# A change to a kernel

A Trainium2 kernel in raw Bass. Each change is traced through the code before it is run; then its result is given, and at the end why.

## The inputs

From the reference program:

~~~python
D_MODEL = 1024
BATCH = 1
SEQ = 256
DEPTH = 2
MLA_HEADS = 4
MLA_NOPE = 128
MLA_ROPE = 64
MLA_V = 128
MLA_Q_RANK = 384
MLA_KV_RANK = 256
ROPE_THETA = 10000.0
DIFF_HEADS = 4
DIFF_QK = 64
DIFF_V = 2 * DIFF_QK
MIX_WIDTH = MLA_HEADS * MLA_V + DIFF_HEADS * DIFF_V
IN_SIZES = (MLA_Q_RANK, MLA_KV_RANK, MLA_ROPE,
            DIFF_HEADS * 2 * DIFF_QK, DIFF_HEADS * 2 * DIFF_QK, DIFF_HEADS * DIFF_V)
IN_COLS = MLA_Q_RANK + MLA_KV_RANK + MLA_ROPE + 3 * DIFF_HEADS * 2 * DIFF_QK
NUM_BUCKETS = 32
MAX_DISTANCE = 128
D_FF_DENSE = 2816
N_EXPERTS = 8
TOP_K = 2
D_FF_EXPERT = 3584
N_DENSE = (DEPTH + 1) // 2
N_MOE = DEPTH // 2
DN_ALPHA = (2 * DEPTH) ** 0.25
DN_BETA = (8 * DEPTH) ** -0.25
BLOCK_Q = 128
PLE_DIM = 256
N_EVEN = (DEPTH + 1) // 2
N_ODD = DEPTH // 2
RG_WIDTH = 512
RG_BLOCKS = 8
RG_BLOCK = RG_WIDTH // RG_BLOCKS
RG_CONV = 4
RG_C = 8.0
ML_HEADS = 4
ML_HEAD_DIM = 128
ML_WIDTH = ML_HEADS * ML_HEAD_DIM
ML_CONV = 4
ML_CHUNK = 64
AT_HEADS = 16
def setup_inputs(seed=0):
    out = dict(first_inputs(seed))
    for name, value in second_inputs(seed + 1).items():
        if name != "x":
            out[name + "_2"] = value
    return out
def setup_inputs(seed=0):
    import zlib
    import numpy as np
    out = dict(_drawn_inputs(seed))
    spreads = {}
    factors = {'mla_q_norm': 8.0,
     'mla_kv_norm': 8.0,
     'diff_lambda': 2.745,
     'diff_norm': 6.262,
     'norm_ple_2': 5.795,
     'rg_b_a_2': 8.0,
     'rg_b_x_2': 8.0,
     'ml_conv_b_2': 7.6,
     'at_q_norm_2': 8.0,
     'at_k_norm_2': 8.0,
     'at_sinks_2': 52.279,
     'ff_conv_b_2': 4.494}
    for name, (base, spread) in spreads.items():
        noise = np.random.default_rng([zlib.crc32(name.encode()), seed]).standard_normal(out[name].shape)
        drawn = base * np.exp(spread * noise) if base else spread * noise
        out[name] = __import__('jax').numpy.asarray(drawn.astype(out[name].dtype))
    for name, factor in factors.items():
        out[name] = (out[name] * factor).astype(out[name].dtype)
    return out
~~~

## The kernel

This version passes the check below. Parts that the changes do not touch are left out, as marked.

~~~python
import math
from contextlib import ExitStack
import numpy as np
import concourse.bass as bass
from concourse import mybir
ALU = mybir.AluOpType
ACT = mybir.ActivationFunctionType
F = mybir.dt.float32
I32 = mybir.dt.int32
FR = mybir.dt.float32r
AX = mybir.AxisListType.X
MUL, ADD, SUB, MAX, MIN = ALU.mult, ALU.add, ALU.subtract, ALU.max, ALU.min
P = 128
CAP = 128
NP = 256 // CAP
NS = 3
NX = 4
# ... lines 18 to 31 left out
def offsets(table):
    at, out = 0, {}
# ... lines 34 to 49 left out
    put("iota", np.tile(np.arange(256), (P, 1)))
# ... lines 51 to 88 left out
    def tick(self, *names):
        self.n += self.step
        self.name(*names)
        return self.sem, self.step
# ... lines 93 to 95 left out
    def of(self, name):
        return self.sem, (self.known.get(name, self.step) if self.draft else self.known[name])
    def last(self):
        return self.sem, self.n
# ... lines 100 to 103 left out
    def add(self, name, src, shape, by="cols", ring=NS):
# ... lines 105 to 184 left out
def build(nc, d, out):
    known, draft = {}, bass.Bass()
    dd = {name: draft.dram_tensor(f"d_{name}", x.shape, x.dtype, kind="Internal").ap() for name, x in d.items()}
    for nc_, d_, out_ in ((draft, dd, draft.dram_tensor("d_out", out.shape, F, kind="Internal").ap()), (nc, d, out)):
        with ExitStack() as ctx:
            program(nc_, ctx, d_, out_, known, nc_ is draft)
class Side:
    def __init__(self, sig, tag, w, slots):
        self.pe, self.act, self.dve, self.pool = (sig(f"{x}_done{tag}") for x in ("pe", "act", "dve", "pool"))
        self.w_hi, self.w_lo = sig(f"w_hi{tag}"), sig(f"w_lo{tag}")
        self.landed = [sig(f"w_landed{tag}{i}", 16) for i in range(slots)]
        self.w = w
        self.hi_at = self.lo_at = self.dma_at = 0
def program(nc, ctx, d, out, known, draft):
    T, V, A, G, Y = nc.tensor, nc.vector, nc.scalar, nc.gpsimd, nc.sync
    def sb(name, shape, dt=F):
        return ctx.enter_context(nc.sbuf_tensor(name, shape, dt))
    def sig(name, step=1):
        return Sig(ctx.enter_context(nc.semaphore(name)), step, known.setdefault(name, {}), draft)
    coff, cn = offsets(CONSTS)
    soff, sn = offsets(SMALLS)
    CT = sb("consts", [P, cn])
    SM = sb("smalls", [P, sn])
    X = sb("X", [P, 2, 1024])
    XT = sb("XT", [P, 8, 256])
    LG = sb("LG", [P, 2, 1024])
    RAW = sb("raw", [P, NS, 2048])
    WH = sb("wh", [P, NU, 1024], FR)
    WL = sb("wl", [P, NU, 1024], FR)
    XH = sb("xh", [P, 8, 256], FR)
    XL = sb("xl", [P, 8, 256], FR)
    YH = sb("yh", [P, 5, 256], FR)
    YL = sb("yl", [P, 5, 256], FR)
    Tz = sb("Tz", [P, 4, 256])
    CS = sb("CS", [P, 2, 256])
    SC = sb("SC", [P, 1024])
    AR = sb("arena", [P, AREA])
# ... lines 222 to 227 stand in the diff
    YHf = YH[:, 0:4, :].rearrange("p a b -> p (a b)")
    YLf = YL[:, 0:4, :].rearrange("p a b -> p (a b)")
    main = Side(sig, "", all_loads(d), NS + NX)
    more = Side(sig, "_again", again_loads(d), NS + NX)
    pe, act, dve, pool = main.pe, main.act, main.dve, main.pool
# ... lines 233 to 238 stand in the diff
        return CT[:, o:o + n]
    def S(name):
        o, n = soff[name]
        return SM[:, o:o + n]
    ident, ones = C("ident"), C("ones")[:, 0:128]
    def ar(o, *shape):
        n = int(np.prod(shape))
        assert o + n <= AREA
        w = AR[:, o:o + n]
        if len(shape) == 2:
            return w.rearrange("p (a b) -> p a b", a=shape[0])
        return w
    def flat(x):
        return x.rearrange("p a b -> p (a b)")
# ... lines 253 to 263 left out
        by, emptied[b] = emptied[b], []
# ... lines 265 to 289 left out
        _, (a, b), by, _, _, _ = s.w.loads[m]
# ... lines 291 to 296 left out
        _, (a, b), by, _, _, _ = s.w.loads[m]
# ... lines 298 to 309 left out
    def hi_to(s, n, end=None):
        while s.hi_at < min(n, len(s.w.units) if end is None else end):
# ... lines 312 to 317 left out
            A.activation(unit(s, i)[0], raw_half(s, i), ACT.Copy).then_inc(*s.w_hi.tick(i))
            s.hi_at += 1
    def lo_to(s, n, end=None):
        while s.lo_at < min(n, len(s.w.units) if end is None else end):
# ... lines 322 to 324 left out
            V.tensor_tensor(lo, raw_half(s, i), hi.bitcast(F), SUB).then_inc(*s.w_lo.tick(i))
# ... lines 326 to 338 left out
        T.matmul(ps, x[0], w[0], start=first, stop=False)
        T.matmul(ps, x[0], w[1], start=False, stop=False)
        return T.matmul(ps, x[1], w[0], start=False, stop=last)
# ... lines 342 to 347 left out
    def act_x(st, c):
        A.activation(XH[:, 2 * c:2 * c + 2, :], XT[:, 2 * c:2 * c + 2, :], ACT.Copy).then_inc(*act.tick(f"{st}.xh{c}"))
    def dve_x(st, c):
        V.wait_ge(*act.of(f"{st}.xh{c}"))
        V.tensor_tensor(XL[:, 2 * c:2 * c + 2, :], XT[:, 2 * c:2 * c + 2, :], XH[:, 2 * c:2 * c + 2, :].bitcast(F),
                        SUB).then_inc(*dve.tick(f"{st}.x{c}"))
# ... lines 354 to 361 left out
    def act_turned(st, ab, t, k, scale, bias):
        o, i, sc = XT[:, k, t * P:(t + 1) * P], pair(ab[t])[:, k * P:(k + 1) * P], scale[:, k:k + 1]
        if bias is None:
            A.activation(o, i, ACT.Copy, scale=sc).then_inc(*act.tick(f"{st}.k{t}"))
        else:
            A.activation(o, i, ACT.Identity, scale=sc, bias=bias[:, k:k + 1]).then_inc(*act.tick(f"{st}.k{t}"))
    def act_keep0(st, ab, scale, bias):
# ... lines 369 to 372 left out
        for b in range(2):
            if b == 0:
                A.wait_ge(*act.last())
            A.activation(XH[:, 4 * b:4 * b + 4, 0:P], XT[:, 4 * b:4 * b + 4, 0:P], ACT.Copy).then_inc(*act.tick(f"{st}.h0"))
    def act_keep1(st, ab, scale, bias):
        def high(c):
            A.activation(XH[:, 2 * c:2 * c + 2, P:256], XT[:, 2 * c:2 * c + 2, P:256], ACT.Copy).then_inc(*act.tick(f"{st}.h1{c}"))
# ... lines 380 to 388 left out
    def dve_keep(st, ab, scale, bias):
# ... lines 390 to 396 left out
        for c in range(4):
            s = slice(2 * c, 2 * c + 2)
            V.wait_ge(*act.of(f"{st}.h1{c}"))
            V.tensor_tensor(XL[:, s, :], XT[:, s, :], XH[:, s, :].bitcast(F), SUB).then_inc(*dve.tick(f"{st}.x{c}"))
    def rsqrt(y, val, x1, hv):
        V.wait_ge(*dve.last())
        V.tensor_scalar(x1.bitcast(I32), val.bitcast(I32), 1, None, ALU.logical_shift_right).then_inc(*dve.tick())
        V.wait_ge(*dve.last())
        V.tensor_scalar(y.bitcast(I32), x1.bitcast(I32), -1.0, float(0x5F3759DF), MUL, ADD).then_inc(*dve.tick())
# ... lines 406 to 426 left out
    def dve_scales(name, i, w, inv_n, eps, at=256):
# ... lines 428 to 441 left out
    def scales_at(w, at=256):
# ... lines 443 to 450 left out
    def dve_soft(st, u, L, bias_ap, scale, ps, W, sink=None):
# ... lines 452 to 460 left out
        V.tensor_reduce(nm, L, AX, MAX, negate=True).then_inc(*dve.tick(f"{st}.m{u}"))
# ... lines 462 to 504 left out
    def dve_ln_z(st, Z, t):
        _, mv, y, _, _, _, _, _ = norm_tiles(t)
        V.tensor_scalar(half(Z, t, 0), half(Z, t, 0), mv[:, 0:1], y, SUB, MUL).then_inc(*dve.tick(f"{st}.z{t}0"))
# ... lines 508 to 510 left out
        A.activation(half(Z, t, 1), half(Z, t, 1), ACT.Identity, scale=y, bias=nb).then_inc(*act.tick(f"{st}.z{t}1"))
    def pool_ln(st, Z, n, when):
        G.wait_ge(*ln_in.of(("ln", n)))
        G.wait_ge(*dve.of(when))
        for t in range(2):
            G.tensor_tensor(X[:, t, :], Z[:, t, :], LG[:, 0, :], MUL).then_inc(*pool.tick())
            G.wait_ge(*pool.last())
            G.tensor_tensor(X[:, t, :], X[:, t, :], LG[:, 1, :], ADD).then_inc(*pool.tick(f"{st}.X{t}"))
    def act_load_ln(n, before):
        l, which = n // 2, n % 2 + 1
# ... lines 521 to 528 left out
        A.activation(half(Z, t, h), half(X, t, h), ACT.Square, scale=1.0 / 32, accum_out=ss[:, h:h + 1]
                     ).then_inc(*act.tick(f"{st}.sq{t}"))
# ... lines 531 to 536 left out
    def act_vector(name, i, dst):
        A.wait_ge(*pe.of(f"{name}.v"))
        A.activation(dst, pair(i), ACT.Copy).then_inc(*act.tick(f"{name}.v"))
    def dve_gain(st, Z, t, b, rows):
        V.tensor_tensor(half(Z, t, b), half(X, t, b), rows[:, b * 512:(b + 1) * 512], MUL).then_inc(*dve.tick(f"{st}.z{t}{b}"))
# ... lines 542 to 549 left out
    def act_rows(st, banks, t, b):
        A.wait_ge(*pe.of(f"{st}.T{t}{b}"))
        A.activation(XH[:, 4 * b:4 * b + 4, t * P:(t + 1) * P], heads(bk(banks[t][b]), 4), ACT.Copy).then_inc(*act.tick(f"{st}.h{t}{b}"))
# ... lines 553 to 557 left out
    def act_mean_square(st, junk, t, b, ready):
        _, _, _, _, _, _, ss, _ = norm_tiles(t)
        A.wait_ge(*dve.of(ready))
        A.activation(junk, half(X, t, b), ACT.Square, scale=1.0 / 32, accum_out=ss[:, b:b + 1]).then_inc(*act.tick(f"{st}.ms"))
# ... lines 562 to 578 left out
    def dve_rows_norm(st, banks, Z, rows, src, ready, early):
        def join(t, b):
            for s, name in ready(t, b):
                V.wait_ge(*s.of(name))
            V.tensor_tensor(half(X, t, b), half(X, t, b), src(t, b), ADD).then_inc(*dve.tick(f"{st}.a{t}{b}"))
# ... lines 584 to 916 left out
    def act_mixer(l):
# ... lines 918 to 998 left out
        for t in range(2):
            A.activation(VM[:, t, :], bk(4 + t), ACT.Copy, scale=scales_at(2)[:, t, 1:2]).then_inc(*act.tick(f"{st}.vM"))
# ... lines 1001 to 1008 left out
        def values(t, b):
            A.wait_ge(*pe.of(f"{st}.aav{t}"))
            A.activation(XH[:, 0:4, t * P:(t + 1) * P], heads(bk(b), 4), ACT.Copy).then_inc(*act.tick(f"{st}.ah{t}"))
# ... lines 1012 to 1020 left out
    def dve_mixer(l, xr):
# ... lines 1022 to 1024 left out
        def maximum(name, pe_name, u, L, ps, scale, mask):
# ... lines 1026 to 1029 left out
            V.tensor_reduce(nm, L, AX, MAX, negate=True).then_inc(*dve.tick(f"{st}.{name}"))
# ... lines 1031 to 1052 left out
        V.wait_ge(*consts_in.of("all"))
# ... lines 1054 to 1062 left out
        V.tensor_tensor(LAM[:, 4:5], LAM[:, 3:4], LAM[:, 2:3], SUB).then_inc(*dve.tick())
# ... lines 1064 to 1067 left out
        V.tensor_copy(flat(DK[:, 0:2, :]), bk(2)).then_inc(*dve.tick(f"{st}.dk0"))
# ... lines 1069 to 1089 left out
        V.tensor_tensor(KRT, bk(6)[:, 256:512], C("cos1"), MUL).then_inc(*dve.tick(f"{st}.krt"))
# ... lines 1091 to 1099 left out
        V.tensor_copy(flat(DPT[1][:, 0:2, :]), bk(0)).then_inc(*dve.tick(f"{st}.dPT1"))
# ... lines 1101 to 1111 left out
        def turned(t):
            V.wait_ge(*act.of(f"{st}.dh{t}"))
            V.scalar_tensor_tensor(XL[:, 4:8, t * P:(t + 1) * P], heads(bk(2 + t), 4), DNL,
                                   XH[:, 4:8, t * P:(t + 1) * P].bitcast(F), MUL, SUB).then_inc(*dve.tick(f"{st}.d{t}"))
# ... lines 1116 to 1119 left out
        V.tensor_tensor(QR, heads(pair(3), 4), C("cos1").unsqueeze(1).to_broadcast([P, 4, 256]), MUL).then_inc(*dve.tick(f"{st}.qR"))
        V.wait_ge(*pe.of(f"{st}.uk"))
        V.wait_ge(*act.of(f"{st}.kr"))
        V.tensor_tensor(KT, heads(pair(0), 4), KS.unsqueeze(1).to_broadcast([P, 4, 256]), MUL).then_inc(*dve.tick(f"{st}.kT"))
# ... lines 1124 to 1131 left out
        def normal(t):
# ... lines 1133 to 1136 left out
            V.tensor_tensor(AE[t], AE[t], r.unsqueeze(2).to_broadcast([P, 4, P * (t + 1)]), MUL).then_inc(*dve.tick(f"{st}.aE{t}"))
# ... lines 1138 to 1145 left out
        def values(t, b):
            V.wait_ge(*act.of(f"{st}.ah{t}"))
            s = slice(t * P, (t + 1) * P)
            V.tensor_tensor(XL[:, 0:4, s], heads(bk(b), 4), XH[:, 0:4, s].bitcast(F), SUB).then_inc(*dve.tick(f"{st}.a{t}"))
        values(0, 6)
        V.wait_ge(*pe.of(f"{st}.aT1"))
        V.tensor_copy(flat(APT[1][:, 0:2, :]), bk(0)).then_inc(*dve.tick(f"{st}.aPT1"))
# ... lines 1153 to 1157 left out
    def pool_bias():
        G.wait_ge(*dve.of("bias.r4"))
        G.dma_start(d["scratch"], R4[0:4, :]).then_inc(*tz_in.tick("r4"))
        base = d["scratch"]
        G.wait_ge(*tz_in.of("r4"))
        G.dma_start(CC, bass.AP(tensor=base.tensor, offset=base.offset, ap=[[1, P], [384, 4], [1, 256]])
                    ).then_inc(*tz_in.tick("tz"))
# ... lines 1165 to 1196 left out
        last = [(j, c) for j in range(nj - tail, nj) for c in range(2)]
# ... lines 1198 to 1217 left out
    def act_hidden_hi(st, j):
# ... lines 1219 to 1222 left out
        A.activation(hh, h, ACT.Copy).then_inc(*act.tick(f"{st}.hh{j}"))
    def dve_hidden(st, j, gu):
        h, q, _, hh, hl = ffn_tiles(j)
        V.wait_ge(*act.of(f"{st}.g{j}"))
        if st != "f0":
            V.tensor_tensor(heads(q, 2), heads(q, 2), RB.unsqueeze(1).to_broadcast([P, 2, 256]), MUL).then_inc(*dve.tick())
# ... lines 1229 to 1232 left out
        V.tensor_tensor(hl, h, hh.bitcast(F), SUB).then_inc(*dve.tick(f"{st}.hl{j}"))
# ... lines 1234 to 1259 left out
    def act_factor(st):
        A.wait_ge(*pe.of(f"{st}.rb"))
        A.activation(RB, bk(0)[:, 0:256], ACT.Copy).then_inc(*act.tick(f"{st}.rb"))
# ... lines 1263 to 1317 left out
    def dve_log1p(dst, e, s, q, steps=()):
# ... lines 1319 to 1326 left out
        yield
        V.tensor_scalar(dst, q, 2.0 / 19, 2.0 / 17, MUL, ADD).then_inc(*dve.tick())
        for n in (15, 13, 11, 9, 7, 5, 3, 1):
# ... lines 1330 to 1333 left out
            if n in steps:
                yield
# ... lines 1336 to 1338 left out
    def act_params():
        A.wait_ge(*dve.of("par.s"))
        A.activation(PW1, PW2, ACT.Exp).then_inc(*act.tick("par.e"))
    def dve_params():
        dve_min_abs(PW2, S("lam"))
        dve.name("par.s")
        V.wait_ge(*act.of("par.e"))
        for _ in dve_log1p(NSP, PW1, PW2, PW3):
            pass
        V.tensor_scalar(PW1, S("lam"), -1.0, 0.0, MUL, MAX).then_inc(*dve.tick())
        V.wait_ge(*dve.last())
# ... lines 1350 to 1355 stand in the diff
        V.tensor_scalar(HBO, S("bin")[:, 20:24], 0.5, None, MUL).then_inc(*dve.tick())
        for n in range(2):
            V.tensor_scalar(DIF[:, 4 * n:4 * n + 4], ident[0:4, 0:4], S("bif")[0:4, n:n + 1], None, MUL
                            ).then_inc(*dve.tick("par"))
    def act_trig():
# ... lines 1361 to 1363 left out
    def dve_trig():
        V.wait_ge(*pos_in.of("all"))
        V.tensor_copy(AN, POS[:, :]).then_inc(*dve.tick())
        V.wait_ge(*dve.last())
        V.tensor_scalar(AN, AN, C("invf"), None, MUL).then_inc(*dve.tick())
# ... lines 1369 to 1385 left out
    ACC = ar(0, 2, 1024)
    HT = [ar(2048 + 512 * b, 512) for b in range(2)]
    TH = [ar(3072 + 512 * b, 512) for b in range(2)]
    SE, GC8 = ar(4096, 2, CAP), ar(4352, 8)
    XE = [x.rearrange("p a b -> p (a b)")[:, 0:8 * CAP].rearrange("p (k c) -> p k c", k=8) for x in XX]
    YE = [x.rearrange("p a b -> p (a b)")[:, 1024:2048] for x in XX]
    ST = [x[:, 4, :] for x in YY]
    HH = [[x[:, k * 512:(k + 1) * 512] for x in (YHf, YLf)] for k in range(2)]
# ... lines 1394 to 1399 stand in the diff
        for t in range(2):
            T.wait_ge(*act.of(f"m1ln.k{t}"))
            if t:
                T.wait_ge(*dve.of("m1ln.k1"))
            for k in range(8):
                i = T.matmul(ps[:, t * 8:(t + 1) * 8], XT[:, k, t * P:(t + 1) * P], S("router")[:, k * 8:(k + 1) * 8],
                             start=k == 0, stop=k == 7)
        i.then_inc(*pe.tick("mo.lg"))
        drained(2, (dve, "mo.lg"))
        hold_clock(2 + 1, 4)
        ps = claim(2)
        T.wait_ge(*dve.of("mo.msk"))
        T.matmul(ps[:, 0:8], C("tri"), RMSK[:, 0:8], start=True, stop=True)
        T.matmul(ps[:, 8:16], C("tri"), RMSK[:, 8:16], start=True, stop=False)
        T.matmul(ps[:, 8:16], ones, RMSK[:, 0:8], start=False, stop=True).then_inc(*pe.tick("mo.pos"))
        ps = claim(0)
        T.matmul(ps[:, 0:8], ones, RMSK[:, 0:8], start=True, stop=False)
        T.matmul(ps[:, 0:8], ones, RMSK[:, 8:16], start=False, stop=True).then_inc(*pe.tick("mo.sum"))
        drained(0, (dve, "mo.sum"))
        drained(2, (dve, "mo.pos"))
        hold_clock(3, 3)
    def act_router():
        for t in range(2):
            A.wait_ge(*dve.of(f"m1ln.X{t}"))
            A.activation(ACC[:, t, :], X[:, t, :], ACT.Copy, scale=ALPHA).then_inc(*act.tick(f"mo.acc{t}"))
        A.wait_ge(*dve.of("mo.df"))
        A.activation(RSM[:, 2:4], RSM[:, 0:2], ACT.Exp).then_inc(*act.tick("mo.e"))
    def dve_router():
        ps = pair(2)
        V.wait_ge(*pe.of("mo.lg"))
        V.tensor_copy(RL, ps[:, 0:16]).then_inc(*dve.tick("mo.lg"))
        V.wait_ge(*dve.last())
        g4 = GTT.rearrange("p (t e j) -> p t e j", t=2, e=8)
        e4 = EQ.rearrange("p (t e j) -> p t e j", t=2, e=8)
        rl = RL.rearrange("p (t e) -> p t e", t=2)
        lj, le = rl.unsqueeze(2).to_broadcast([P, 2, 8, 8]), rl.unsqueeze(3).to_broadcast([P, 2, 8, 8])
        V.tensor_tensor(e4, lj, le, ALU.is_equal).then_inc(*dve.tick())
        V.tensor_tensor(g4, lj, le, ALU.is_gt).then_inc(*dve.tick())
        V.wait_ge(*dve.last())
        V.tensor_tensor(e4, e4, C("tri8").rearrange("p (e j) -> p e j", e=8).unsqueeze(1).to_broadcast([P, 2, 8, 8]), MUL
# ... lines 1440 to 1443 left out
        V.tensor_reduce(RRANK, GTT.rearrange("p (n j) -> p n j", j=8), AX, ADD).then_inc(*dve.tick("mo.rank"))
        V.wait_ge(*dve.last())
        V.tensor_scalar(RMSK, RRANK, 2.0, None, ALU.is_lt).then_inc(*dve.tick("mo.msk"))
        for t in range(2):
            V.max(T8[:, t * 8:(t + 1) * 8], RL[:, t * 8:(t + 1) * 8]).then_inc(*dve.tick("mo.t8"))
        V.wait_ge(*dve.last())
        tv = T8.rearrange("p (t e) -> p t e", t=2)
        V.tensor_tensor(RSM[:, 0:2], tv[:, :, 1], tv[:, :, 0], SUB).then_inc(*dve.tick("mo.df"))
        V.wait_ge(*pe.of("mo.pos"))
        V.tensor_copy(RPOS, ps[:, 0:16]).then_inc(*dve.tick("mo.pos"))
        V.wait_ge(*dve.last())
    def dve_gates():
        V.wait_ge(*act.of("mo.e"))
        V.tensor_scalar(RSM[:, 4:6], RSM[:, 2:4], 1.0, None, ADD).then_inc(*dve.tick())
        V.wait_ge(*dve.last())
        V.reciprocal(RSM[:, 4:6], RSM[:, 4:6]).then_inc(*dve.tick())
        V.wait_ge(*dve.last())
        V.tensor_tensor(RSM[:, 6:8], RSM[:, 4:6], RSM[:, 2:4], MUL).then_inc(*dve.tick())
        V.tensor_scalar(RGATE, RRANK, 0.0, None, ALU.is_equal).then_inc(*dve.tick())
        V.tensor_scalar(RS2, RRANK, 1.0, None, ALU.is_equal).then_inc(*dve.tick())
        V.wait_ge(*dve.last())
        for t in range(2):
            r = slice(t * 8, (t + 1) * 8)
            V.tensor_scalar(RGATE[:, r], RGATE[:, r], RSM[:, 4 + t:5 + t], None, MUL).then_inc(*dve.tick())
            V.wait_ge(*dve.last())
            V.scalar_tensor_tensor(RGATE[:, r], RS2[:, r], RSM[:, 6 + t:7 + t], RGATE[:, r], MUL, ADD).then_inc(*dve.tick("mo.gate"))
        V.wait_ge(*pe.of("mo.sum"))
        V.tensor_reduce(RSM[:, 8:9], pair(0)[:, 0:8], AX, MAX).then_inc(*dve.tick("mo.sum"))
        V.wait_ge(*dve.last())
# ... lines 1473 to 1488 stand in the diff
                T.transpose(MB[:, t * P:(t + 1) * P], SE[:, t, :], ident)
            for t in range(2):
                i = T.matmul(MB[:, 256:257], SE[:, t, :], RGATE[:, t * 8 + e:t * 8 + e + 1], start=t == 0, stop=t == 1)
            i.then_inc(*s.pe.tick(f"st{e}"))
            mb[:] = [(s.act, f"st{e}")]
        def gather(e, b):
# ... lines 1495 to 1504 stand in the diff
        def scatter(e, n):
            t, h = n // 2, n % 2
            to = scatter_bank(e, n)
            T.wait_ge(*s.dve.of(f"y{e}.{h}"))
            if e < 7:
                take_mb()
            for z in range(2):
                i = T.matmul(to, ST[e % 2][:, t * P:(t + 1) * P], YE[z][:, h * 512:(h + 1) * 512], start=z == 0, stop=z == 1)
# ... lines 1513 to 1515 left out
        def turn(e, j):
# ... lines 1517 to 1520 left out
            for c in range(4):
                i = T.transpose(TB[:, c * P:(c + 1) * P], HT[k][:, c * P:(c + 1) * P], ident)
            i.then_inc(*s.pe.tick(f"ht{e}.{j}"))
        def product(e, j, m):
            for n in range(2):
                if (j, m) == (0, 0):
                    T.wait_ge(*s.dve.of(f"xe{e}.{n}"))
                for c, u in enumerate(s.w.un[f"{'gu'[m]}{e}.{j}.{n}"]):
                    w = unit(s, u)
                    T.wait_ge(*s.w_lo.of(u))
                    for k in range(2):
                        kk = 4 * n + 2 * c + k
                        i = step_b(GU[(e + j) % 2][m], tuple(x[:, kk, :] for x in XE), tuple(q[:, k, :] for q in w), kk == 0, kk == 7)
                    i.then_inc(*s.pe.tick(("unit", u), f"{'gu'[m]}{e}.{j}"))
# ... lines 1535 to 1541 stand in the diff
                    T.wait_ge(*s.w_lo.of(u))
                    for h in range(2):
                        i = step_b(YB[h], tuple(x[:, o:o + P] for x in HH[(e + j) % 2]),
                                   tuple(q[:, 0, h * 512:(h + 1) * 512] for q in w), (j, n, c) == (0, 0, 0), (j, n, c) == (6, 1, 1))
                    i.then_inc(*s.pe.tick(("unit", u), f"down{e}.{j}"))
# ... lines 1547 to 1549 left out
        T.wait_ge(*s.dve.of("sel0"))
        gather(0, 0)
        gather(0, 1)
        for e in range(8):
            for j in range(7):
# ... lines 1555 to 1573 stand in the diff
            down(e, 5)
            turn(e, 6)
            if e < 7:
                gather(e + 1, 1)
            down(e, 6)
# ... lines 1579 to 1582 left out
    def act_experts(s):
        end = s.w.moe_end[1]
        def prepared(e):
            A.wait_ge(*s.pe.of(f"st{e}"))
            A.activation(ST[e % 2], MB[:, 0:256], ACT.Copy).then_inc(*s.act.tick())
            A.activation(GC8[:, e:e + 1], MB[:, 256:257], ACT.Copy).then_inc(*s.act.tick(f"st{e}"))
        def gathered(e, b):
            A.wait_ge(*s.pe.of(f"xe{e}.{b}"))
            A.activation(XE[0][:, 4 * b:4 * b + 4, :], gather_bank(e, b).rearrange("p (k c) -> p k c", k=4), ACT.Copy
                         ).then_inc(*s.act.tick(f"xe{e}.{b}"))
        def turned(e, j):
            A.wait_ge(*s.pe.of(f"ht{e}.{j}"))
            A.activation(HH[(e + j) % 2][0], TB, ACT.Copy).then_inc(*s.act.tick(f"hh{e}.{j}"))
        def silu(e, j):
            A.wait_ge(*s.pe.of(f"g{e}.{j}"))
            A.activation(TH[(e + j) % 2], GU[(e + j) % 2][0], ACT.Silu).then_inc(*s.act.tick(f"g{e}.{j}"))
        gathered(0, 0)
        gathered(0, 1)
        for e in range(8):
# ... lines 1602 to 1608 stand in the diff
                if s is main and (e, j) == (1, 3):
# ... lines 1610 to 1616 stand in the diff
                gathered(e + 1, 0)
            hi_to(s, s.w.un[f"d{e}.5.1"][1] + NU, end)
            turned(e, 6)
            if e < 7:
# ... lines 1621 to 1632 stand in the diff
                n, io = t * 8 + e, C("iota")[:, o:o + CAP]
                V.tensor_scalar(SE[:, t, :], io, RPOS[:, n:n + 1], RMSK[:, n:n + 1], ALU.is_equal, MUL
                                ).then_inc(*s.dve.tick(f"sel{e}"))
        def gathered(e, b):
            V.wait_ge(*s.act.of(f"xe{e}.{b}"))
            V.tensor_tensor(XE[1][:, 4 * b:4 * b + 4, :], gather_bank(e, b).rearrange("p (k c) -> p k c", k=4),
                            XE[0][:, 4 * b:4 * b + 4, :].bitcast(F), SUB).then_inc(*s.dve.tick(f"xe{e}.{b}"))
        def turned(e, j):
            V.wait_ge(*s.act.of(f"hh{e}.{j}"))
            V.tensor_tensor(HH[(e + j) % 2][1], TB, HH[(e + j) % 2][0].bitcast(F), SUB).then_inc(*s.dve.tick(f"hl{e}.{j}"))
# ... lines 1643 to 1648 stand in the diff
                                   ).then_inc(*s.dve.tick(f"h{e}.{j}"))
        def scattered(e, n):
# ... lines 1651 to 1661 stand in the diff
        gathered(0, 0)
        gathered(0, 1)
        for e in range(8):
            for j in range(7):
# ... lines 1666 to 1678 stand in the diff
            if e < 7:
                gathered(e + 1, 0)
            lo_to(s, s.w.un[f"d{e}.5.1"][1] + NU, end)
            turned(e, 6)
# ... lines 1683 to 1689 stand in the diff
        for n in range(4):
            scattered(7, n)
        s.dve.name("end")
    second = {}
    def read_flag(eng):
        eng.wait_ge(*dve.of("mo.flag"))
        second[eng.engine] = eng.value_load(FL[0:1, 1:2])
    def again(eng, body):
        eng.wait_ge(*dve.of("end"))
        with eng.If(second[eng.engine] == 1):
            body()
            eng.wait_ge(*more.dve.of("end"))
    N2 = SC[:, 0:48].rearrange("p (t n) -> p t n", t=2)
    NM0, NM0D = flat(XT[:, 0:4, :]), ar(2048, 2, 128)
# ... lines 1704 to 1737 left out
    def dve_out():
        var, y, x1, hv, v = (N2[:, :, n] for n in (13, 14, 15, 16, 20))
        for t in range(2):
            stats = norm_tiles(t)[0]
            for h in range(2):
                V.bn_stats(stats[:, h, :], half(ACC, t, h)).then_inc(*dve.tick())
# ... lines 1744 to 1752 left out
        for t, h in ((0, 0), (0, 1), (1, 0), (1, 1)):
            c = slice(h * 512, (h + 1) * 512)
            x = half(X, t, h)
            V.scalar_tensor_tensor(x, half(ACC, t, h), N2[:, t, 12:13], LG[:, 0, c], SUB, MUL).then_inc(*dve.tick())
            V.wait_ge(*dve.last())
            V.scalar_tensor_tensor(x, x, N2[:, t, 14:15], LG[:, 1, c], MUL, ADD).then_inc(*dve.tick(f"moln.X{t}{h}"))
# ... lines 1759 to 1768 left out
        for t in range(2):
            V.tensor_scalar(NM0D[:, t, :], ident, N2[:, t, 14:15], None, MUL).then_inc(*dve.tick("nm0.d"))
# ... lines 1771 to 1785 left out
    def pe_hybrid():
# ... lines 1787 to 1794 left out
        def gate_inputs():
            ps, wif = claim(1), S("wif").rearrange("p (k n) -> p k n", k=8)
            T.wait_ge(*dve.of("par"))
# ... lines 1798 to 1904 left out
    def act_hybrid():
# ... lines 1906 to 1950 left out
        A.activation(flat(XC), flat(AA), ACT.Square).then_inc(*act.tick("hy.a2"))
# ... lines 1952 to 1962 left out
        A.activation(flat(TR), flat(TR), ACT.Sqrt, scale=-1.0).then_inc(*act.tick("hy.sqrt"))
# ... lines 1964 to 1966 left out
        A.activation(flat(GZ), flat(GR), ACT.Square, scale=math.sqrt(0.044715)).then_inc(*act.tick("hy.g2"))
        hi_to(main, u0 + 18)
        A.wait_ge(*dve.of("hy.gin"))
        A.activation(flat(GZ), flat(GZ), ACT.Tanh, scale=GELU_C).then_inc(*act.tick("hy.gt"))
        hi_to(main, u0 + 20)
        for c in range(2):
            A.wait_ge(*dve.of("hy.rg"))
            A.activation(YH[:, 2 * c:2 * c + 2, :], MT[:, 2 * c:2 * c + 2, :], ACT.Copy).then_inc(*act.tick(f"hyo.xh{c}"))
        A.wait_ge(*pe.of("hy.T0"))
        A.activation(HP[0], heads(pair(3)[:, 0:512], 4), ACT.Copy).then_inc(*act.tick("hy.p0"))
        A.wait_ge(*pe.of("hy.T1"))
        A.activation(HP[1][:, 2:4, :], heads(pair(2), 4)[:, 2:4, :], ACT.Copy).then_inc(*act.tick("hy.p1"))
# ... lines 1979 to 2000 left out
    def dve_hybrid():
# ... lines 2002 to 2017 left out
        def weigh_in(t):
# ... lines 2019 to 2022 left out
            V.tensor_tensor(HL[t][:, :, 0:W], heads(pair(1 - t)[:, 0:4 * W], 4),
                            C("maskM")[:, 256 - W:256].unsqueeze(1).to_broadcast([P, 4, W]), ADD).then_inc(*dve.tick(f"hy.b{t}"))
# ... lines 2025 to 2031 left out
        def divisors():
            for t in range(2):
                V.tensor_reduce(DN[:, 4 * t:4 * t + 4], HL[t][:, :, 0:P * (t + 1)], AX, ADD).then_inc(*dve.tick())
# ... lines 2035 to 2289 left out
    def act_window():
# ... lines 2291 to 2307 left out
        def turned(u):
            A.wait_ge(*pe.of(f"wi.T{u}"))
            w = 512 // (P * (u % 2 + 1))
            for i, b in enumerate(PT_BANKS[u]):
                A.activation(flat(WP[u % 4][:, w * i:w * i + w, :]), bk(b), ACT.Copy).then_inc(*act.tick(f"wi.pt{u}"))
# ... lines 2313 to 2325 left out
        for t in range(2):
            A.activation(WV[:, t, :], bk(t)[:, 0:256], ACT.Copy, scale=RR[:, t:t + 1]).then_inc(*act.tick("wi.v"))
# ... lines 2328 to 2357 left out
    def dve_window():
# ... lines 2359 to 2386 left out
        def masked(u):
# ... lines 2388 to 2392 left out
            for i, b in enumerate(LG_BANKS[u]):
                if t:
                    V.tensor_tensor(L[:, 2 * i:2 * i + 2, :], heads(bk(b), 2),
                                    C("maskW").unsqueeze(1).to_broadcast([P, 2, W]), ADD).then_inc(*dve.tick(f"wi.l{u}"))
# ... lines 2397 to 2400 left out
        def maxima(u):
# ... lines 2402 to 2406 left out
            V.tensor_reduce(x, L, AX, MAX, negate=True).then_inc(*dve.tick())
# ... lines 2408 to 2495 left out
    def pe_ple(l, turn):
# ... lines 2497 to 2511 left out
        for t in range(2):
            drained(p[t], (dve, f"{st}.X{t}1"))
# ... lines 2514 to 2522 left out
        A.activation(half(TG, t, h), res(PLE_O[l], t, h), ACT.Tanh, scale=NH[:, t:t + 1]).then_inc(*act.tick(f"{st}.t{t}{h}"))
    def dve_ple(l, t, h):
# ... lines 2525 to 2530 left out
        V.scalar_tensor_tensor(half(X, t, h), half(TG, t, h), 0.5, half(X, t, h), MUL, ADD
                               ).then_inc(*dve.tick(f"{st}.X{t}{h}"))
# ... lines 2533 to 2537 left out
    def of(sem, st):
        return lambda t, h: [(sem, f"{st}{t}{h}")]
# ... lines 2540 to 2569 left out
    def scalar_program():
        A.dma_start(XT[:, :, :], d["xT"].rearrange("(k p) n -> p k n", p=P)).then_inc(*x_in.tick("all"))
        A.dma_start(CT[:, :], d["consts"]).then_inc(*consts_in.tick())
        A.dma_start(SM[:, :], d["smalls"]).then_inc(*consts_in.tick("all"))
        A.dma_start(X[:, :, :], d["x"].rearrange("(t p) n -> p t n", p=P)).then_inc(*res_in.tick("all"))
        A.dma_start(POS[:, :], d["positions"].partition_broadcast(P)).then_inc(*pos_in.tick("all"))
        A.dma_start(BV[:, :], d["b_v"].partition_broadcast(P)).then_inc(*b_v_in.tick("all"))
        act_load_ln(0, [])
        A.wait_ge(*x_in.of("all"))
# ... lines 2579 to 2617 left out
    def vector_program():
# ... lines 2619 to 2625 left out
        dve_norm_x("f0ln", ar(4096, 2, 1024), (0, 3), S("g20"), S("b20"), bank(F0_Y),
                   lambda t, h: [(pe, f"f0.y{t}{h}"), (pool, f"m0ln.X{t}")])
# ... lines 2628 to 2630 left out
        again(V, lambda: dve_experts(more, CAP))
        dve_out()
        dve_hybrid()
        for l in range(2):
# ... lines 2635 to 2646 left out
            if l == 0:
                Z = ar(2048, 2, 1024)
                V.wait_ge(*act.of("nm1.v"))
                for t in range(2):
                    for h in range(2):
                        dve_ple(0, t, h)
                        V.wait_ge(*dve.last())
                        dve_gain("nm1", Z, t, h, flat(Tz))
                for t in range(2):
                    for b in range(2):
                        dve_rows("nm1", NM1, t, b)
                dve_window()
        for t in range(2):
            for h in range(2):
                dve_ple(1, t, h)
# ... lines 2662 to 2668 stand in the diff
        load_to(main, main.w.moe_end[0])
        again(Y, lambda: load_to(more, len(more.w.loads)))
        load_to(main, len(main.w.loads))
        for t in range(2):
            for h in range(2):
                Y.wait_ge(*dve.of(f"p1.X{t}{h}"))
                Y.dma_start(out[t * P:(t + 1) * P, h * 512:(h + 1) * 512], half(X, t, h)).then_inc(*out_done.tick("all"))
        Y.wait_ge(*out_done.of("all"))
# ... lines 2677 to 2777 left out
~~~

## The check

Each version is built for the chip and then run in the instruction-level simulator with its race detector on. The run must end, and the outputs must be finite and agree with the reference within bounds. A version can fail by a data race, a semaphore race, a deadlock, NaN or inf, wrong values, a read of memory that it has not written, or a refusal by the build. The simulator fills memory that was never written with NaN and refuses most reads of bytes that still belong to an earlier tile.

## Change 1, to the kernel above

~~~diff
--- before.py
+++ after.py
@@ -222,6 +222,9 @@
     POS = sb("pos", [P, 256], I32)
     BV = sb("bv", [P, 512])
     FL = sb("flag", [P, 8], I32)
+    IDX = sb("idx", [P, 8], I32)
+    XD = nc.dram_tensor("token_rows", (1536, 1024), F, kind="Internal").ap()
+    YD = nc.dram_tensor("expert_rows", (1024, 1024), F, kind="Internal").ap()
     PSM = ctx.enter_context(nc.psum_tensor("psum", [P, 8, 512], F))
     XX, YY, CK = (XH, XL), (YH, YL), (YH[:, 3:5, :], YL[:, 3:5, :])
     MT = XT
@@ -233,6 +236,7 @@
     un = main.w.un
     x_in, consts_in, pos_in = sig("xT_landed", 16), sig("consts_landed", 16), sig("pos_landed", 16)
     b_v_in = sig("bv_landed", 16)
+    filled, sent, rows_in, rows_out, back_in = (sig(f"{x}_landed", 16) for x in ("fill", "sent", "rows_in", "rows_out", "back"))
     res_in, ln_in, tz_in, out_done = sig("x_landed", 16), sig("ln_landed", 16), sig("tz_landed", 16), sig("out_landed", 16)
     def C(name):
         o, n = coff[name]
@@ -1350,6 +1354,9 @@
         V.tensor_tensor(NSP, NSP, PW1, ADD).then_inc(*dve.tick())
         V.wait_ge(*dve.last())
         V.tensor_scalar(NSP, NSP, -4.0, None, MUL).then_inc(*dve.tick())
+        V.tensor_tensor(GTT, ident, C("iota")[:, 0:128], MUL).then_inc(*dve.tick())
+        V.wait_ge(*dve.last())
+        V.tensor_reduce(PIX, GTT, AX, ADD).then_inc(*dve.tick("par.pix"))
         V.tensor_scalar(HBA, S("rba"), 0.5, None, MUL).then_inc(*dve.tick())
         V.tensor_scalar(HBX, S("rbx"), 0.5, None, MUL).then_inc(*dve.tick())
         V.tensor_scalar(HMN, S("mnorm"), 0.5, None, MUL).then_inc(*dve.tick())
@@ -1394,6 +1401,9 @@
     GU = [[PSM[:, 2 * k + m, :] for m in range(2)] for k in range(2)]
     YB, TB, MB = [PSM[:, 4 + h, :] for h in range(2)], PSM[:, 6, :], PSM[:, 7, :]
     RL, RPOS, RMSK, RGATE, RRANK, RS2 = (SC[:, 512 + 16 * n:528 + 16 * n] for n in range(6))
+    PIX, GEFF = SC[:, 1016:1017], SC[:, 908:912]
+    XS, YS, G0 = flat(XT[:, 0:4, :]), flat(XT[:, 4:8, :]), ar(4608, 1024)
+    BACK = [G0, XS, YS, G0]
     T8, GTT, EQ, RSM = SC[:, 608:624], SC[:, 640:768], SC[:, 768:896], SC[:, 896:920]
     def pe_router():
         ps = claim(2)
@@ -1473,16 +1483,75 @@
         V.tensor_scalar(RSM[:, 9:10], RSM[:, 8:9], float(CAP), None, ALU.is_gt).then_inc(*dve.tick())
         V.wait_ge(*dve.last())
         V.tensor_copy(FL[:, 1:2], RSM[:, 9:10]).then_inc(*dve.tick("mo.flag"))
+    def dve_places():
+        def each(x):
+            return x.rearrange("p (r t e) -> p r t e", r=2, t=2)
+        kept, at, both, row = EQ[:, 0:16], EQ[:, 16:32], EQ[:, 32:64], EQ[:, 64:96]
+        back, in7, to, in8, spare = (EQ[:, 96 + 4 * n:100 + 4 * n] for n in range(5))
+        te = "p (t e) -> p t e"
+        V.tensor_scalar(kept, RPOS, float(CAP), None, ALU.is_lt).then_inc(*dve.tick())
+        V.scalar_tensor_tensor(at.rearrange(te, t=2), C("iota")[:, 0:8].unsqueeze(1).to_broadcast([P, 2, 8]), 128.0,
+                               RPOS.rearrange(te, t=2), MUL, ADD).then_inc(*dve.tick())
+        V.tensor_scalar(spare, C("iota")[:, 0:4], 128.0, 1024.0, MUL, ADD).then_inc(*dve.tick())
+        V.wait_ge(*dve.last())
+        for r in range(2):
+            V.scalar_tensor_tensor(both[:, 16 * r:16 * r + 16], RRANK, float(r), kept, ALU.is_equal, MUL).then_inc(*dve.tick())
+        V.tensor_scalar(spare, spare, PIX, None, ADD).then_inc(*dve.tick())
+        V.wait_ge(*dve.last())
+        for r in range(2):
+            V.tensor_tensor(row[:, 16 * r:16 * r + 16], both[:, 16 * r:16 * r + 16], at, MUL).then_inc(*dve.tick())
+        V.wait_ge(*dve.last())
+        yield
+        rt = "p (r t) -> p r t"
+        for x, y, n in ((back, row, 7), (in7, both, 7), (to, row, 8), (in8, both, 8)):
+            V.tensor_reduce(x.rearrange(rt, r=2), each(y)[:, :, :, 0:n], AX, ADD).then_inc(*dve.tick())
+        V.wait_ge(*dve.last())
+        V.tensor_tensor(in8, in8, spare, MUL).then_inc(*dve.tick())
+        V.tensor_tensor(to, to, spare, ADD).then_inc(*dve.tick())
+        V.tensor_tensor(GEFF, in7, RSM[:, 4:8], MUL).then_inc(*dve.tick("mo.geff"))
+        V.wait_ge(*dve.last())
+        V.tensor_tensor(to, to, in8, SUB).then_inc(*dve.tick())
+        V.wait_ge(*dve.last())
+        V.tensor_copy(IDX[:, 0:4], to).then_inc(*dve.tick())
+        V.tensor_copy(IDX[:, 4:8], back).then_inc(*dve.tick("mo.idx"))
+    def pool_rows():
+        G.dma_start(XD[0:1024, :].rearrange("(a n) m -> a n m", a=4), d["x"].unsqueeze(0).to_broadcast([4, 256, 1024])
+                    ).then_inc(*filled.tick("all"))
+    def pool_experts():
+        G.wait_ge(*filled.of("all"))
+        G.wait_ge(*dve.of("mo.idx"))
+        for n in range(4):
+            G.indirect_dma_start(out=XD, out_offset=bass.IndirectOffsetOnAxis(ap=IDX[:, n:n + 1], axis=0),
+                                 in_=X[:, n % 2, :], in_offset=None).then_inc(*sent.tick("all"))
+        G.wait_ge(*sent.of("all"))
+        for e in range(1, 8):
+            if e > 1:
+                G.wait_ge(*pe.of(f"xe{e - 1}.1"))
+            G.dma_start(XS, XD[128 * e:128 * e + 128, :]).then_inc(*rows_in.tick(e))
+            G.wait_ge(*act.of(f"y{e - 1}.1"))
+            G.dma_start(YD[128 * e - 128:128 * e, :], YS).then_inc(*rows_out.tick(e - 1))
+        G.wait_ge(*rows_out.of(6))
+        for n in range(4):
+            if n == 1:
+                G.wait_ge(*pe.of("xe7.1"))
+            if n == 3:
+                G.wait_ge(*dve.of("back0"))
+            G.indirect_dma_start(out=BACK[n], out_offset=None, in_=YD,
+                                 in_offset=bass.IndirectOffsetOnAxis(ap=IDX[:, 4 + n:5 + n], axis=0)
+                                 ).then_inc(*back_in.tick(n))
     def gather_bank(e, b):
         return YB[1] if (e, b) == (0, 1) else MB
     def scatter_bank(e, n):
         return bk(n) if e == 7 else MB
+    def by_matrix(s, e):
+        return s is more or e == 7
     def pe_experts(s):
         mb = []
         def take_mb():
             for z, name in mb:
                 T.wait_ge(*z.of(name))
         def prepare(e):
+            T.wait_ge(*dve.of("mo.gate"))
             T.wait_ge(*s.dve.of(f"sel{e}"))
             take_mb()
             for t in range(2):
@@ -1495,10 +1564,15 @@
             to = gather_bank(e, b)
             if to is MB:
                 take_mb()
-            for k in range(4):
-                for t in range(2):
-                    i = T.matmul(to[:, k * CAP:(k + 1) * CAP], X[:, t, (4 * b + k) * P:(4 * b + k + 1) * P], SE[:, t, :],
-                                 start=t == 0, stop=t == 1)
+            if s is main and e:
+                T.wait_ge(*rows_in.of(e))
+                for k in range(4):
+                    i = T.transpose(to[:, k * CAP:(k + 1) * CAP], XS[:, (4 * b + k) * P:(4 * b + k + 1) * P], ident)
+            else:
+                for k in range(4):
+                    for t in range(2):
+                        i = T.matmul(to[:, k * CAP:(k + 1) * CAP], X[:, t, (4 * b + k) * P:(4 * b + k + 1) * P], SE[:, t, :],
+                                     start=t == 0, stop=t == 1)
             i.then_inc(*s.pe.tick(f"xe{e}.{b}"))
             if to is MB:
                 mb[:] = [(s.dve, f"xe{e}.{b}")]
@@ -1535,7 +1609,7 @@
         def down(e, j):
             T.wait_ge(*s.dve.of(f"hl{e}.{j}"))
             if j == 0 and e > 0:
-                T.wait_ge(*s.dve.of(f"y{e - 1}.1"))
+                T.wait_ge(*(s.dve if by_matrix(s, e - 1) else s.act).of(f"y{e - 1}.1"))
             for n in range(2):
                 for c, u in enumerate(s.w.un[f"d{e}.{j}.{n}"]):
                     w, o = unit(s, u), (2 * n + c) * P
@@ -1555,19 +1629,18 @@
                 if (e, j) > (0, 1):
                     T.wait_ge(*s.dve.of(f"h{e}.{j - 2}" if j > 1 else f"h{e - 1}.{j + 5}"))
                 product(e, j, 0)
-                if (e, j) == (0, 0):
-                    T.wait_ge(*dve.of("mo.gate"))
+                if (e, j) == (0, 0) and by_matrix(s, 0):
                     prepare(0)
                 if j:
                     turn(e, j - 1)
-                if e > 0 and j in (1, 2):
+                if e > 0 and j in (1, 2) and by_matrix(s, e - 1):
                     scatter(e - 1, 2 * j - 2)
                 product(e, j, 1)
-                if e > 0 and j in (1, 2):
+                if e > 0 and j in (1, 2) and by_matrix(s, e - 1):
                     scatter(e - 1, 2 * j - 1)
                 if 0 < j < 6:
                     down(e, j - 1)
-                if j == 4 and e < 7:
+                if j == 4 and e < 7 and by_matrix(s, e + 1):
                     prepare(e + 1)
             if e < 7:
                 gather(e + 1, 0)
@@ -1602,7 +1675,7 @@
             for j in range(7):
                 hi_to(s, s.w.un[f"g{e}.{j}.1"][1] + NU, end)
                 silu(e, j)
-                if (e, j) == (0, 0):
+                if (e, j) == (0, 0) and by_matrix(s, 0):
                     prepared(0)
                 if j:
                     turned(e, j - 1)
@@ -1610,7 +1683,7 @@
                     read_flag(A)
                     act_load_ln(3, [(dve, "m1ln.X1")])
                 hi_to(s, s.w.un[f"u{e}.{j}.1"][1] + NU, end)
-                if j == 4 and e < 7:
+                if j == 4 and e < 7 and by_matrix(s, e + 1):
                     hi_to(s, s.w.un[f"d{e}.{j - 1}.1"][1] + NU, end)
                     prepared(e + 1)
             if e < 7:
@@ -1621,12 +1694,17 @@
                 gathered(e + 1, 1)
             hi_to(s, s.w.un[f"d{e}.6.1"][1] + NU, end)
             A.wait_ge(*s.pe.of(f"down{e}.6"))
+            if not by_matrix(s, e) and e > 0:
+                A.wait_ge(*rows_out.of(e - 1))
             for h in range(2):
-                A.activation(YE[0][:, h * 512:(h + 1) * 512], YB[h], ACT.Copy).then_inc(*s.act.tick(f"y{e}.{h}"))
+                y = YE[0] if by_matrix(s, e) else YS
+                A.activation(y[:, h * 512:(h + 1) * 512], YB[h], ACT.Copy).then_inc(*s.act.tick(f"y{e}.{h}"))
     def dve_experts(s, o):
         end = s.w.moe_end[1]
         def select(e):
-            if e > 0:
+            if s is main and e:
+                V.wait_ge(*pe.of("xe0.1"))
+            elif e > 0:
                 V.wait_ge(*s.pe.of(f"xe{e - 1}.1"))
                 V.wait_ge(*s.pe.of(f"st{e - 1}"))
             for t in range(2):
@@ -1643,6 +1721,9 @@
         def hidden(e, j):
             V.wait_ge(*s.pe.of(f"u{e}.{j}"))
             V.wait_ge(*s.act.of(f"g{e}.{j}"))
+            if not by_matrix(s, e):
+                V.tensor_tensor(HT[(e + j) % 2], TH[(e + j) % 2], GU[(e + j) % 2][1], MUL).then_inc(*s.dve.tick(f"h{e}.{j}"))
+                return
             if j == 0:
                 V.wait_ge(*s.act.of(f"st{e}"))
             V.scalar_tensor_tensor(HT[(e + j) % 2], TH[(e + j) % 2], GC8[:, e:e + 1], GU[(e + j) % 2][1], MUL, MUL
@@ -1651,11 +1732,19 @@
             t, h = n // 2, n % 2
             a = ACC[:, t, h * 512:(h + 1) * 512]
             V.wait_ge(*s.pe.of(f"sc{e}.{n}"))
-            if e > 0:
+            if s is main:
+                V.wait_ge(*dve.of(f"back{2 + t}"))
+            elif e > 0:
                 V.wait_ge(*s.dve.of(f"sc{e - 1}.{n}"))
-            elif s is main:
-                V.wait_ge(*act.of(f"mo.acc{t}"))
             V.tensor_tensor(a, a, scatter_bank(e, n), ADD).then_inc(*s.dve.tick(f"sc{e}.{n}"))
+        def returned(n):
+            t = n % 2
+            V.wait_ge(*back_in.of(n))
+            V.wait_ge(*act.of(f"mo.acc{t}"))
+            if n > 1:
+                V.wait_ge(*dve.of(f"back{n - 2}"))
+            V.scalar_tensor_tensor(ACC[:, t, :], BACK[n], GEFF[:, n:n + 1], ACC[:, t, :], MUL, ADD).then_inc(*dve.tick(f"back{n}"))
+        places = dve_places()
         select(0)
         if s is main:
             dve_gates()
@@ -1666,13 +1755,17 @@
                 lo_to(s, s.w.un[f"g{e}.{j}.1"][1] + NU, end)
                 if j:
                     turned(e, j - 1)
-                if e > 0 and j in (1, 2):
+                if e > 0 and j in (1, 2) and by_matrix(s, e - 1):
                     scattered(e - 1, 2 * j - 2)
                 lo_to(s, s.w.un[f"u{e}.{j}.1"][1] + NU, end)
                 hidden(e, j)
-                if e > 0 and j in (1, 2):
+                if e > 0 and j in (1, 2) and by_matrix(s, e - 1):
                     scattered(e - 1, 2 * j - 1)
-                if j == 3 and e < 7:
+                if s is main and e == 0 and j in (1, 2):
+                    next(places, None)
+                if s is main and e == 7 and 1 < j < 6:
+                    returned(j - 2)
+                if j == 3 and e < 7 and by_matrix(s, e + 1):
                     select(e + 1)
                 if s is main and (e, j) == (1, 3):
                     read_flag(V)
@@ -1683,7 +1776,7 @@
             if e < 7:
                 gathered(e + 1, 1)
             lo_to(s, s.w.un[f"d{e}.6.1"][1] + NU, end)
-            for h in range(2):
+            for h in range(2 if by_matrix(s, e) else 0):
                 V.wait_ge(*s.act.of(f"y{e}.{h}"))
                 V.tensor_tensor(YE[1][:, h * 512:(h + 1) * 512], YB[h], YE[0][:, h * 512:(h + 1) * 512].bitcast(F), SUB
                                 ).then_inc(*s.dve.tick(f"y{e}.{h}"))
@@ -2662,7 +2755,9 @@
     def gpsimd_program():
         pool_bias()
         pool_ln("m0ln", ar(0, 2, 1024), 0, "f0.hl0")
+        pool_rows()
         pool_ln("f0ln", ar(4096, 2, 1024), 1, "f0ln.x3")
+        pool_experts()
     def sync_program():
         load_to(main, main.w.ld["g2.0.0"])
         read_flag(Y)
~~~

### Trace

1. Inventory.
- Allocation: adds IDX (int32, [P,8]) and the DRAM tensors XD [1536,1024] and YD [1024,1024].
- Semaphores, step 16: filled, sent, rows_in, rows_out, back_in.
- dve_params: computes PIX through GTT.
- Aliases: PIX = SC 1016, GEFF = SC 908:912, XS = XT chunks 0-3, YS = XT chunks 4-7, G0 = arena 4608:5632, BACK = [G0, XS, YS, G0].
- New bodies: dve_places, pool_rows, pool_experts, by_matrix.
- PE: the mo.gate wait moves into prepare; gathers 1-7 become transposes of XS; scatter and prepare are limited to by_matrix; down waits on act or dve.
- ACT: y goes to YS for experts 0-6.
- DVE: select, hidden, scattered, returned and the loop conditions change.
- gpsimd_program: calls pool_rows and pool_experts.

2. Indices. `at` is 128e + RPOS, and `kept` is RPOS < 128. `both` for r is (RRANK == r)*kept, and `row` is both*at. The spare row is 1024 + 128n + p for n 0..3, so at most 1024+384+127 = 1535, inside 1536. Then to = row + spare - in8*spare, which gives either the kept row or the spare row. Can two tokens share a destination in one scatter? Kept positions are distinct within an expert and spare rows are distinct by n and p, so none repeats. `back` excludes expert 7 and falls to row 0 with GEFF 0. Row 0 of YD is written by expert 0, so the value is finite.

3. Gate order. n = 2r + t. The scatter uses X[:, n%2, :], and GEFF multiplies RSM[:,4:8]. RSM 4,5 are the first gates for t 0,1 and 6,7 the second gates, so the orders match. GEFF lies at RSM offset 12..15, above RSM 9, the last used. The scratch runs EQ 0:96 and then five groups of four up to 116, inside 128. Every dependent pair has `V.wait_ge(*dve.last())` between it.

4. PIX. ident*iota summed along the row gives p. It is written in dve_params and read in dve_places. Whether anything between writes SC 1016, or reads GTT beside the new write, depends on omitted lines.

5. DRAM coverage. The fill writes XD rows 0..1023 with finite x. `filled.of("all")` precedes the scatters. Four scatters tick sent to 64, and the only wait is for the last value, 64, so mixed completions do no harm. Unused slots hold plain x rows and give finite expert rows. YD 0..895 is stored before `rows_out.of(6)` passes, and back indices stay below 896.

6. XS reuse. The first load, e=1, comes after mo.idx, which follows mo.lg on DVE, so the router matmuls have finished with XT. Load e=2 waits for xe1.1, whose last transpose is the last reader of XS. A middle trip, e=4: xe3.1, load, gather(4,0) waits `rows_in.of(4)` = 64. The previous load was already consumed before xe3.1, so only one rows_in DMA is in flight.

7. YS reuse. Expert 0: ACT writes both halves, Pool waits y0.1, stores, and rows_out reaches 16. Expert 1: ACT waits `rows_out.of(0)` before writing. Expert 6 waits rows_out.of(5). One store is in flight at a time, so that semaphore is clean as well.

8. Does Pool deadlock with PE? Load e needs xe{e-1}.1 and the earlier store of y{e-2}. Gather e is issued before down{e-1}.6, while y{e-1} comes after it, and load e is issued before Pool waits for y{e-1}.1. There is no cycle.

9. Removed matrix work. For main experts 0..6, sel1..sel6 and st0..st6 are gone. hidden no longer waits for st and multiplies TH by the up product; the gate is applied later through GEFF. select(7) waits for xe0.1, the last reader of the first SE. prepare(7) then waits for sel7 and mo.gate. down(e,0) waits for ACT's y{e-1}.1, the only reader of YB now. In the second pass by_matrix is always true and the old waits remain.

10. Operands. The transposes read fp32 XS and ident in SBUF and fill four 128-column blocks of one bank. The new tensor_tensor in hidden has one PSUM input. Pool touches only SBUF and DRAM. No illegal operand appears.

11. Return transfers. Pool waits `rows_out.of(6)` and issues n=0 into G0 (back_in to 16). For n=1 it waits `pe.of("xe7.1")`. Does that separate n=0 from n=1? xe7.1 is issued before down6.6, which precedes y6.1, which precedes the store behind rows_out 6. The wait is therefore already met. n=2 has no wait at all. Three indirect DMAs are in flight, all incrementing back_in, with targets 16, 32 and 48. Only n=3 is held, by back0.

12. The reader is returned(0): `V.wait_ge(*back_in.of(0))`, that is back_in >= 16. The Trainium skill's DMA page says 16 engines finish independently, each posting +1, and that two in-flight DMAs sharing a semaphore can satisfy the first's threshold with the second's increments. Some engines' +1 from n=1 or n=2 can stand in for missing ones from n=0, and G0 is then read partly old. returned(1) at 32 has the same ambiguity with n=2. Issue on one Pool queue does not keep the increments of n=1 and n=2 behind those of n=0. Does another wait close it? returned also waits for mo.acc, which is far older, and for back{n-2}; neither concerns the transfer. The question stays open as a fault.

13. Destinations of the returns. XS is free after xe7.1. YS is free after rows_out 6. G0 is reused for n=3 only after back0. G0 lies above SE and GC8 (4096..4360). These byte ranges are ordered apart from the defective threshold. scattered(7) waits back{2+t}, which orders ACC.

14. Ranking. Data, indices and buffer reuse trace clean on the printed lines, with SC usage partly unseen. The outstanding fault is back_in: intermediate thresholds waited while up to three DMAs increment it. It holds by construction, since the xe7.1 wait is always already satisfied. A detector that treats one Pool queue as ordered would let it through; otherwise it is reported as a wait that different increments can meet. The forecast is a semaphore race on back_in.

Verdict before the run: it fails with a semaphore race (chance of passing: 27 in 100).

### Result

The version failed with a semaphore race.

~~~text
SemaphoreRace: DVE (I-21908) waits for semaphore $134 back_landed >= 16, which can be met by Pool (I-31412) (incremented it to 16) and also by Pool (I-31419) (incremented it to 48): on hardware the wait may pass after either.
~~~

## Trying a fix

Steps 11 and 12 found it: semaphore $134 is `back_in`, DVE's wait for 16 is `returned(0)`, and Pool's increments to 16 and 48 belong to returns 0 and 2. The same slip affects the wait for 32. Each return needs its own semaphore, which preserves their overlap.

~~~diff
--- before.py
+++ after.py
@@ -237,5 +237,6 @@
     x_in, consts_in, pos_in = sig("xT_landed", 16), sig("consts_landed", 16), sig("pos_landed", 16)
     b_v_in = sig("bv_landed", 16)
-    filled, sent, rows_in, rows_out, back_in = (sig(f"{x}_landed", 16) for x in ("fill", "sent", "rows_in", "rows_out", "back"))
+    filled, sent, rows_in, rows_out = (sig(f"{x}_landed", 16) for x in ("fill", "sent", "rows_in", "rows_out"))
+    back_in = [sig(f"back{n}_landed", 16) for n in range(4)]
     res_in, ln_in, tz_in, out_done = sig("x_landed", 16), sig("ln_landed", 16), sig("tz_landed", 16), sig("out_landed", 16)
     def C(name):
@@ -1539,5 +1540,5 @@
             G.indirect_dma_start(out=BACK[n], out_offset=None, in_=YD,
                                  in_offset=bass.IndirectOffsetOnAxis(ap=IDX[:, 4 + n:5 + n], axis=0)
-                                 ).then_inc(*back_in.tick(n))
+                                 ).then_inc(*back_in[n].tick(n))
     def gather_bank(e, b):
         return YB[1] if (e, b) == (0, 1) else MB
@@ -1740,5 +1741,5 @@
         def returned(n):
             t = n % 2
-            V.wait_ge(*back_in.of(n))
+            V.wait_ge(*back_in[n].of(n))
             V.wait_ge(*act.of(f"mo.acc{t}"))
             if n > 1:
~~~

Each return now raises only its own semaphore from 0 to 16, so no other transfer can meet its wait. `rows_in` and `rows_out` have one transfer in flight each, and `sent` is waited only at its total. Three more semaphores should fit. The remaining risk is a hidden fault: left-out uses of the scratch columns, `G0` or the transposed tiles, or the changed expert arithmetic. Buffer orders on the printed lines look sound, so passing is likely. Chance of passing: 77 in 100.

The patched version passed the check.

The run confirms that one semaphore per return cures the fault; the patched version was not run on a chip. The four transfers and their overlap stay, and no order between them is added, at the price of three more semaphores. The wait for 48 had the same slip: return 3 is held only by `back0`, which does not show that returns 1 and 2 have landed. The patch mends it too.

## Why change 1 failed

The rule is the message's: no uncounted increment may be able to meet a wait. Before the change ACC took its expert sums from PSUM, behind `s.pe.of(f"sc{e}.{n}")`, and no return DMA existed.

A chip can be harmed. By the Trainium skill's DMA page (DMA: Bandwidth & Descriptors), each engine adds 1 when its own share lands. DVE could then read `G0` before all of return 0 has landed. The wrong read was not run.

The trace in hindsight. The forecast was right, and steps 11 and 12 decided it. The result settles step 14's doubt: issue on one Pool queue did not satisfy the check. Step 12 names the ambiguity at 16 and 32 and leaves out the one at 48. Step 4, and the SC remark in step 14, rested on left-out lines. Steps 5, 6 and 7 cleared `sent`, `rows_in` and `rows_out`; the patched version keeps all three as they were and passes.

To carry over. When a change adds several DMAs that share one semaphore and a reader waits for intermediate totals, check that each later DMA is issued only after the earlier wait has passed, or after the transfers that it counts have landed. A guard that is already met, such as `xe7.1` here, separates nothing.
